# A change to a kernel

A Trainium2 kernel in Tile for eight cores. Each change is traced through the code before it is run; then its result is given, and at the end why.

## The inputs

From the reference program:

~~~python
D_MODEL = 1024
BATCH = 1
SEQ = 256
DEPTH = 1
CHUNK = 64
N_ATTN_HEADS = 8
HEAD_DIM = 64
D_ATTN = N_ATTN_HEADS * HEAD_DIM
LEFT_CHUNKS = 8
BAND = (LEFT_CHUNKS + 1) * CHUNK
REL_MAX = 128
REL_MIN = -(CHUNK - 1)
N_REL = REL_MAX - REL_MIN + 1
D_CONV = D_MODEL - D_ATTN
CONV_WIDTH = 31
D_MIX = D_ATTN + D_CONV
D_IN_COLS = 3 * D_ATTN + 2 * D_CONV
N_EXPERTS = 32
TOP_K = 4
D_EXPERT = D_MODEL
SWIGLU_ALPHA = 1.702
SWIGLU_LIMIT = 7.0
RMS_EPS = 1e-5
LN_EPS = 1e-5
kernel_name = "hymba_conformer_chunkattn_moe_block"
_drawn_inputs = setup_float32
def setup_float32(seed: int = 0) -> dict:
    key = jax.random.key(0)
    ks = jax.random.split(key, 20)
    f32 = jnp.float32
    L = DEPTH
    def nrm(k, shape, scale):
        return scale * jax.random.normal(k, shape, f32)
    return {
        "x": nrm(ks[0], (BATCH, SEQ, D_MODEL), 1.0),
        "norm_mix_g": 1.0 + nrm(ks[1], (L, D_MODEL), 0.02),
        "w_in": nrm(ks[2], (L, D_MODEL, D_IN_COLS), D_MODEL ** -0.5),
        "conv_dw_w": nrm(ks[3], (L, CONV_WIDTH, D_CONV), CONV_WIDTH ** -0.5),
        "conv_dw_b": nrm(ks[4], (L, D_CONV), 0.02),
        "conv_ln_g": 1.0 + nrm(ks[5], (L, D_CONV), 0.02),
        "conv_ln_b": nrm(ks[6], (L, D_CONV), 0.02),
        "rel_bias": nrm(ks[7], (L, N_ATTN_HEADS, N_REL), 0.1),
        "w_out": nrm(ks[8], (L, D_MIX, D_MODEL), D_MIX ** -0.5),
        "norm_ffn_g": 1.0 + nrm(ks[9], (L, D_MODEL), 0.02),
        "router_w": nrm(ks[10], (L, D_MODEL, N_EXPERTS), D_MODEL ** -0.5),
        "router_b": nrm(ks[11], (L, N_EXPERTS), 0.01),
        "exp_w_gate": nrm(ks[12], (L, N_EXPERTS, D_MODEL, D_EXPERT), D_MODEL ** -0.5),
        "exp_b_gate": nrm(ks[13], (L, N_EXPERTS, D_EXPERT), 0.02),
        "exp_w_up": nrm(ks[14], (L, N_EXPERTS, D_MODEL, D_EXPERT), D_MODEL ** -0.5),
        "exp_b_up": nrm(ks[15], (L, N_EXPERTS, D_EXPERT), 0.02),
        "exp_w_down": nrm(ks[16], (L, N_EXPERTS, D_EXPERT, D_MODEL), D_EXPERT ** -0.5),
        "exp_b_down": nrm(ks[17], (L, N_EXPERTS, D_MODEL), 0.02),
        "norm_final_g": 1.0 + nrm(ks[18], (D_MODEL,), 0.02),
    }
def setup_float32(seed=0):
    import zlib
    import numpy as np
    out = dict(_drawn_inputs(seed))
    spreads = {}
    factors = {'exp_b_gate': 6.565, 'exp_b_up': 8.0, 'exp_b_down': 6.317, 'norm_final_g': 2.904}
    for name, (base, spread) in spreads.items():
        noise = np.random.default_rng([zlib.crc32(name.encode()), seed]).standard_normal(out[name].shape)
        drawn = base * np.exp(spread * noise) if base else spread * noise
        out[name] = __import__('jax').numpy.asarray(drawn.astype(out[name].dtype))
    for name, factor in factors.items():
        out[name] = (out[name] * factor).astype(out[name].dtype)
    return out
def setup_inputs():
    return {k: jnp.asarray(v).astype(jnp.bfloat16) for k, v in setup_float32(0).items()}
~~~

## The kernel

This version passes the check below. Parts that the changes do not touch are left out, as marked.

~~~python
import concourse.bass as bass
import concourse.tile as tile
from concourse import mybir
ACT = mybir.ActivationFunctionType
OP = mybir.AluOpType
AX = mybir.AxisListType
BF = mybir.dt.bfloat16
F32 = mybir.dt.float32
F16 = mybir.dt.float16
GROUPS = [list(range(8))]
ALL = ("core_a", "core_b", "hbm")
CAP = 64
NE = 4
LIM = 7.0
def input_shard_spec():
    return {
        "w_in": (None, None, ALL),
        "conv_dw_w": (None, None, ALL),
        "conv_dw_b": (None, ALL),
        "conv_ln_g": (None, ALL),
        "conv_ln_b": (None, ALL),
        "rel_bias": (None, ALL, None),
# ... lines 23 to 29 left out
def kernel(tc: tile.TileContext, ins: dict, outs: list) -> None:
    nc = tc.nc
    out = outs[0]
    pe, dve, act, pool, sp = nc.tensor, nc.vector, nc.scalar, nc.gpsimd, nc.sync
    from contextlib import ExitStack
    with ExitStack() as stack:
        cst = stack.enter_context(tc.sbuf_pool(name="cst", bufs=1))
        wrk = stack.enter_context(tc.sbuf_pool(name="wrk", bufs=1))
# ... lines 38 to 40 left out
        dr = stack.enter_context(tc.tile_pool(name="dr", bufs=1, space=bass.MemoryType.DRAM))
        def bank(k, dt=F32, name=None):
            return ps.tile([128, 512 if dt == F32 else 1024], dt, tag=f"b{k}", name=name or f"bank{k}")
        def big(name, dt=BF):
            return c4.tile([128, 2112], dt, tag="c4", name=name)
        seq = tc.keep_in_program_order
        neghalf = cst.tile([128, 2], F32, name="neghalf")
        dve.memset(neghalf[:], -0.5)
        warm = cst.tile([128, 1], F32, name="warm")
# ... lines 50 to 54 left out
        onesb = cst.tile([128, 128], BF, name="onesb")
# ... lines 56 to 58 left out
        wi = wrk.tile([128, 8, 320], BF, tag="p5", name="wi")
        for i in range(4):
            sp.dma_start(out=wi[:, 2 * i:2 * i + 2, :], in_=w_in[:, 2 * i:2 * i + 2, :])
        wo = wrk.tile([128, 1024], BF, tag="p2d", name="wo")
        gm = wrk.tile([8, 128], BF, name="gm")
        cw = wrk.tile([32, 2, 64], BF, name="cw")
        Ed = dr.tile([1, 512], BF, name="Ed")
        Bm = wrk.tile([128, 256], BF, tag="Bm", name="Bm")
        rb_ = ins["rel_bias"][0, 0:1, :]
        def toeplitz(src, off, rows, cols):
            return bass.AP(src.tensor, src.offset + off, [[1, rows], [1, cols]])
        row = wrk.tile([1, 2432], BF, tag="row", name="row")
        R_FG, R_NG, R_LG, R_LB, R_RB, R_CB = 0, 1024, 2048, 2112, 2176, 2208
        ident = cst.tile([128, 128], BF, name="ident")
        identh = cst.tile([128, 128], F16, name="identh")
        identf = cst.tile([128, 128], F32, name="identf")
        pool.affine_select(out=identh[:], in_=onesb[:], compare_op=OP.is_equal, fill=0.0, base=0, pattern=[[-1, 128]], channel_multiplier=1)
        eps = cst.tile([128, 1], F32, name="eps")
# ... lines 77 to 82 left out
        bg = wrk.tile([128, 128], BF, name="bg")
        bu = wrk.tile([128, 128], BF, name="bu")
        dve.memset(bg[:], 0.0)
        dve.memset(bu[:], 0.0)
        flip = cst.tile([128, 128], BF, name="flip")
        pool.affine_select(out=flip[:], in_=onesb[:], compare_op=OP.is_equal, fill=0.0, base=-127, pattern=[[1, 128]], channel_multiplier=1)
        bdn = wrk.tile([NE, 1024], BF, tag="p2e", name="bdn")
        hc = wrk.tile([128, 288], F16, name="hc")
# ... lines 91 to 104 left out
        W = {}
        stream = []
        late = late_loads()
        def load_w(kind, e):
            t = wp.tile([128, 8, 1024], BF, tag="w", name=f"w_{kind}{e}")
# ... lines 110 to 116 left out
            for ks, fs in cuts:
                d = sp.dma_start(out=t[:, ks, fs], in_=src[:, ks, fs])
                back = 4
                if len(stream) >= back:
                    tc.add_manual_dep(d.ins, stream[-back].ins.name, mybir.DependencyInfo(mybir.DependencyClass.Sync, mybir.DependencyReason.DATA), reason="pace the stream")
# ... lines 122 to 126 left out
        ORDER = [(kind, e) for e in range(NE) for kind in "gu"] + [("d", e) for e in range(NE)]
        for kind, e in ORDER:
            load_w(kind, e)
        def heat(k, n):
            pj = bank(k, name="heat")
            for _ in range(n):
                seq(pe.matmul(pj[:, 0:512], lhsT=onesb[:], rhs=onesb[:].unsqueeze(1).to_broadcast([128, 4, 128]), start=True, stop=True))
        heat(7, 13)
        ss = wrk.tile([128, 4], F32, name="ss")
        junk = wrk.tile([128, 1024], BF, tag="p2a", name="junk")
        junk2 = wrk.tile([128, 1024], BF, tag="p2b", name="junk2")
# ... lines 138 to 141 left out
        ms = wrk.tile([128, 2], F32, name="ms")
        dve.tensor_tensor(out=ms[:], in0=ss[:, 0:2], in1=ss[:, 2:4], op=OP.add)
        dve.tensor_scalar(out=ms[:], in0=ms[:], scalar1=1.0 / 1024, scalar2=1e-5, op0=OP.mult, op1=OP.add)
        rs = wrk.tile([128, 2], F32, name="rs")
        seq(pool.tensor_tensor(out=rs[:], in0=ms[:], in1=neghalf[:], op=OP.pow))
# ... lines 147 to 152 left out
        seq(dve.tensor_copy(out=identf[:], in_=identh[:]))
        rwb = wrk.tile([128, 4, 64], BF, name="rwb")
        seq(pool.dma_start(out=row[0:1, R_FG:R_FG + 1024], in_=ins["norm_ffn_g"][0:1, :]))
        seq(pool.dma_start(out=row[0:1, R_NG:R_NG + 1024], in_=ins["norm_final_g"].rearrange("(o f) -> o f", o=1)))
        seq(pool.dma_start(out=row[0:1, R_RB:R_RB + 32], in_=ins["router_b"][0:1, :]))
        seq(pool.dma_start(out=rwb[:], in_=ins["router_w"][0].rearrange("(j m h) e -> m j (h e)", j=4, h=2)))
        utri = cst.tile([128, 128], BF, name="utri")
        pool.affine_select(out=utri[:], in_=onesb[:], compare_op=OP.is_gt, fill=0.0, base=0, pattern=[[1, 128]], channel_multiplier=-1)
        iotac = cst.tile([128, CAP], F32, name="iotac")
        pool.iota(iotac[:], pattern=[[1, CAP]], base=1, channel_multiplier=0, allow_small_or_imprecise_dtypes=True)
        pg = bank(6, BF)
        pe.transpose(pg[:, 0:8], gm[:], ident[0:8, 0:8])
        gT = wrk.tile([128, 8], F32, name="gT")
        act.copy(out=gT[:], in_=pg[:, 0:8])
        pw = bank(5, BF)
        pe.transpose(pw[:, 0:32], cw[:].rearrange("k s c -> k (s c)"), ident[0:32, 0:32])
        cwT = wrk.tile([128, 32], BF, name="cwT")
        act.mul(out=cwT[:], in_=pw[:, 0:32], mul=0.5)
        snd = big("snd", F16)
        pool.memset(snd[0:64, 0:2048], 0.0)
        hT = big("hT", F16)[:, 0:2048].rearrange("p (k n) -> p k n", k=8)
        for k in range(8):
# ... lines 175 to 177 left out
            if k % 2 == 0:
                seq(dve.tensor_scalar(out=hT[:, k, :], in0=pt[:, 0:256], scalar1=gT[:, k:k + 1], scalar2=None, op0=OP.mult))
            else:
                act.activation(out=hT[:, k, :], in_=pt[:, 0:256], func=ACT.Copy, scale=gT[:, k:k + 1])
        rcv = big("rcv", F16)
        for i, (c0, n) in enumerate(((0, 128), (128, 128), (256, 64))):
            pp = bank(4 + i)
            for k in range(8):
                if n == 128:
                    seq(pe.matmul(pp[:, 0:256], lhsT=wi[:, k, c0:c0 + n], rhs=hT[:, k, :], start=(k == 0), stop=(k == 7)))
                    continue
                for t in range(2):
                    seq(pe.matmul(pp[64 * t:64 * t + 64, 0:128], lhsT=wi[:, k, c0:c0 + n], rhs=hT[:, k, t * 128:(t + 1) * 128], start=(k == 0), stop=(k == 7),
                                  tile_position=(0, 64 * t), skip_group_check=True))
            if n == 64:
                for t in range(2):
                    seq(act.copy(out=snd[0:64, bass.ds((pid * 5 + 4) % 8 * 256 + t * 128, 128)], in_=pp[64 * t:64 * t + 64, 0:128]))
                continue
            for j in range(2):
                dst = snd[0:64, bass.ds((pid * 5 + (2 * i + j)) % 8 * 256, 256)]
                seq((dve.tensor_copy if i == 1 else act.copy)(out=dst, in_=pp[64 * j:64 * j + 64, 0:256]))
        with tc.collective(replica_groups=GROUPS, shared_outs=[rcv[0:64, 0:2048]], sems=1, stream="sp") as cc:
            inc = cc.remote_dma_broadcast_einops(rcv[0:64, 0:2048].rearrange("p (r f) -> p r f", r=8), snd[0:64, 0:2048].rearrange("p (r f) -> p r f", r=8),
                                                 remote_sem=cc.sems[0], rearrange="R p S f -> S p R f")
            cc.wait_inc(cc.sems[0], inc, acquire=[rcv[0:64, 0:2048]])
        id64 = wrk.tile([128, 64], BF, name="id64")
        with nc.allow_low_precision(reason="0/1 entries"):
            seq(dve.tensor_reduce(out=id64[:], in_=ident[:].rearrange("p (s c) -> p c s", s=2), axis=AX.X, op=OP.add))
        D = wrk.tile([128, 16, 64], BF, tag="p2c", name="D")
        seq(dve.tensor_tensor(out=D[:], in0=id64[:].unsqueeze(1).to_broadcast([128, 16, 64]),
                              in1=cwT[:].rearrange("p (u s) -> p u s", s=2)[:, :, 0:1].to_broadcast([128, 16, 64]), op=OP.mult))
        sel16 = wrk.tile([128, 16], BF, name="sel16")
        selT = wrk.tile([128, 2, 32], BF, name="selT")
        G32 = wrk.tile([128, 32], F32, name="G32")
        G = cst.tile([128, 4, 32], F32, name="G")
# ... lines 213 to 215 left out
        selown = wrk.tile([128, 2, 32], BF, name="selown")
# ... lines 217 to 219 left out
        for t in range(2):
            pool.tensor_copy(out=selT[:, t, t * 16:(t + 1) * 16], in_=sel16[:])
        seq(dve.tensor_reduce(out=G32[:], in_=identf[:].rearrange("p (j i) -> p i j", i=32), axis=AX.X, op=OP.add))
        pool.tensor_copy(out=G[:], in_=G32[:].unsqueeze(1).to_broadcast([128, 4, 32]))
        s32 = wrk.tile([32, 4], F32, name="s32")
        seq(dve.tensor_reduce(out=s32[:], in_=identf[0:32, 0:32].rearrange("p (r k) -> p k r", k=4), axis=AX.X, op=OP.add))
        seq(dve.tensor_scalar(out=s32[:], in0=s32[:], scalar1=1.0 / 512, scalar2=None, op0=OP.mult))
        selCB = wrk.tile([128, 2, 32], BF, name="selCB")
        with nc.allow_low_precision(reason="0/1 entries"):
            seq(dve.tensor_reduce(out=selCB[:], in_=ident[:].rearrange("p (s c i) -> p c i s", s=2, c=2), axis=AX.X, op=OP.add))
        def strip(i, lo=0, n=256):
            return rcv[0:64, bass.ds((pid + 8 * i) // 5 * 256 + lo, n)]
        pb = bank(0)
        for lo, n, src in ((0, 64, R_CB), (64, 64, R_LG), (128, 64, R_LB), (192, 32, R_RB)):
            pe.matmul(pb[:, lo:lo + n], lhsT=onesb[0:1, :], rhs=row[0:1, src:src + n], start=True, stop=True)
        qT = wrk.tile([64, 256], F16, tag="qT", name="qT")
        kT = wrk.tile([64, 256], F16, tag="kT", name="kT")
        seq(act.mul(out=qT[:], in_=strip(0), mul=0.125))
        seq(dve.tensor_copy(out=kT[:], in_=strip(1)))
        th = wrk.tile([64, 256], F32, tag="k1a", name="th")
        seq(act.activation(out=th[:], in_=strip(4), func=ACT.Tanh, scale=0.5))
        dve.scalar_tensor_tensor(out=hc[0:64, 30:286], in0=th[:], scalar=1.0, in1=strip(3), op0=OP.add, op1=OP.mult)
        dve.scalar_tensor_tensor(out=hc[64:128, 31:287], in0=th[:], scalar=1.0, in1=strip(3), op0=OP.add, op1=OP.mult)
        v = wrk.tile([128, 2, 64], F16, name="v")
# ... lines 244 to 248 left out
        psc = bank(7)
        for lo, q0, k0, b0 in ((0, 0, 0, 0), (128, 128, 0, 128), (256, 128, 128, 0)):
            pe.matmul(psc[:, lo:lo + 128], lhsT=qT[:, q0:q0 + 128], rhs=kT[:, k0:k0 + 128], start=True, stop=False)
            pe.matmul(psc[:, lo:lo + 128], lhsT=Bm[:, b0:b0 + 128], rhs=flip[:], start=False, stop=True)
        sc = psc
        nmx = wrk.tile([128, 2], F32, name="nmx")
        sm = wrk.tile([128, 2], F32, name="sm")
        P = wrk.tile([128, 384], F16, name="P")
        rsm = wrk.tile([128, 2], F32, name="rsm")
        for t, (lo, hi) in enumerate(((0, 128), (128, 384))):
            dve.tensor_reduce(out=nmx[:, t:t + 1], in_=sc[:, lo:hi], axis=AX.X, op=OP.max, negate=True)
            act.activation(out=P[:, lo:hi], in_=sc[:, lo:hi], func=ACT.Exp, bias=nmx[:, t:t + 1], accum_out=sm[:, t:t + 1])
        pcv = bank(4)
        for t in range(2):
            for u in range(16):
                c0 = 2 * u + t * 128
                pe.matmul(pcv[:, t * 64:(t + 1) * 64], lhsT=hc[:, c0:c0 + 128], rhs=D[:, u, :], start=(u == 0), stop=(u == 15))
        cbb = wrk.tile([128, 224], F32, name="cbb")
        act.copy(out=cbb[:, 0:64], in_=pb[:, 0:64])
        act.mul(out=cbb[:, 64:192], in_=pb[:, 64:192], mul=0.5)
        act.copy(out=cbb[:, 192:224], in_=pb[:, 192:224])
        def bc2(ap):
            return ap.unsqueeze(1).to_broadcast([128, 2, 64])
        cv = wrk.tile([128, 2, 64], F32, tag="cv", name="cv")
        dve.tensor_tensor(out=cv[:], in0=pcv[:, 0:128].rearrange("p (t c) -> p t c", t=2), in1=bc2(cbb[:, 0:64]), op=OP.add)
        cs = wrk.tile([128, 4], F32, name="cs")
        cq = wrk.tile([128, 2, 64], F32, tag="cq", name="cq")
        seq(dve.tensor_reduce(out=cs[:, 0:2], in_=cv[:], axis=AX.X, op=OP.add))
        seq(dve.tensor_tensor(out=cq[:], in0=cv[:], in1=cv[:], op=OP.mult))
        seq(dve.tensor_reduce(out=cs[:, 2:4], in_=cq[:], axis=AX.X, op=OP.add))
        pst = bank(6)
        seq(pe.transpose(pst[0:4, 0:128], cs[:], identf[:]))
        st = wrk.tile([4, 128], F32, name="st")
        seq(dve.tensor_copy(out=st[:], in_=pst[0:4, 0:128]))
        sta = wrk.tile([32, 128], F32, name="sta")
# ... lines 284 to 286 left out
        mix = wrk.tile([128, 2, 128], F16, name="mix")
# ... lines 288 to 290 left out
        PT = wrk.tile([128, 384], F16, name="PT")
        seq(dve.tensor_copy(out=PT[:], in_=ppt[:, 0:384]))
        seq(dve.reciprocal(out=rsm[:], in_=sm[:]))
        pav = bank(1)
        pe.matmul(pav[:, 0:64], lhsT=PT[:, 0:128], rhs=v[:, 0, :], start=True, stop=True)
        pe.matmul(pav[:, 64:128], lhsT=PT[:, 128:256], rhs=v[:, 0, :], start=True, stop=False)
        pe.matmul(pav[:, 64:128], lhsT=PT[:, 256:384], rhs=v[:, 1, :], start=False, stop=True)
        for t in range(2):
            act.activation(out=mix[:, t, 0:64], in_=pav[:, t * 64:(t + 1) * 64], func=ACT.Copy, scale=rsm[:, t:t + 1])
        gb = wrk.tile([128, 2, 64], F32, tag="gb", name="gb")
# ... lines 301 to 304 left out
        nmu = wrk.tile([128, 2], F32, name="nmu")
        dve.tensor_scalar(out=nmu[:], in0=pst2[:, 0:2], scalar1=-1.0, scalar2=None, op0=OP.mult)
        var = wrk.tile([128, 2], F32, name="var")
        seq(dve.tensor_tensor(out=var[:], in0=pst2[:, 0:2], in1=nmu[:], op=OP.mult))
        seq(dve.tensor_tensor(out=var[:], in0=var[:], in1=pst2[:, 2:4], op=OP.add))
        seq(dve.tensor_scalar(out=var[:], in0=var[:], scalar1=0.0, scalar2=1e-5, op0=OP.max, op1=OP.add))
        lrs = wrk.tile([128, 2], F32, name="lrs")
        seq(pool.tensor_tensor(out=lrs[:], in0=var[:], in1=neghalf[:], op=OP.pow))
        z = wrk.tile([128, 2, 64], F32, name="z")
        for t in range(2):
# ... lines 315 to 317 left out
        zt = wrk.tile([128, 2, 64], F32, tag="zt", name="zt")
# ... lines 319 to 321 left out
        for i, r in enumerate((R_FG, R_NG)):
            for j in range(4):
                seq(pe.matmul(pgl[32 * j:32 * j + 32, i * 256:(i + 1) * 256], lhsT=onesb[0:1, 0:32], rhs=row[0:1, r + j * 256:r + (j + 1) * 256],
                          start=True, stop=True, tile_position=(0, 32 * j), skip_group_check=True))
        gL = wrk.tile([128, 2, 256], F32, name="gL")
        act.copy(out=gL[:].rearrange("p i c -> p (i c)"), in_=pgl[:])
        px2 = bank(7, name="px2")
        for t in range(2):
            for j in range(4):
                seq(pe.matmul(px2[32 * j:32 * j + 32, 0:256], lhsT=selown[:, t, :], rhs=xt[:, t, j * 256:(j + 1) * 256],
                          start=(t == 0), stop=False, tile_position=(0, 32 * j), skip_group_check=True))
        pmt = bank(2, F16)
        for t in range(2):
            pe.transpose(pmt[:, t * 128:(t + 1) * 128], mix[:, t, :], identh[:])
        mixT = wrk.tile([128, 256], F16, name="mixT")
        act.copy(out=mixT[:], in_=pmt[:, 0:256])
        part = big("part1", F16)[:, 0:2048].rearrange("p (t f) -> p t f", t=2)
        for t in range(2):
            for h in range(2):
                po = bank(3 + 2 * t + h)
                pe.matmul(po[:], lhsT=mixT[:, t * 128:(t + 1) * 128], rhs=wo[:, h * 512:(h + 1) * 512], start=True, stop=True)
                (act.copy if h else dve.tensor_copy)(out=part[:, t, h * 512:(h + 1) * 512], in_=po[:])
        recv = big("recv1", F16)[:, 0:2048].rearrange("p (t f) -> p t f", t=2)
        with tc.collective(replica_groups=GROUPS, shared_outs=[recv], sems=1, stream="s1") as cc:
            inc = cc.remote_dma_broadcast_einops(recv, part, remote_sem=cc.sems[0], rearrange="R (S a) t f -> S (R a) t f")
            cc.wait_inc(cc.sems[0], inc, acquire=[recv])
        rw = wrk.tile([128, 4, 2, 32], F32, tag="rw", name="rw")
        pool.tensor_copy(out=rw[:].rearrange("m j h e -> m j (h e)"), in_=rwb[:])
        for t in range(2):
            for j in range(4):
                pe.matmul(px2[32 * j:32 * j + 32, 0:256], lhsT=selT[:, t, :], rhs=recv[:, t, j * 256:(j + 1) * 256],
                          start=False, stop=(t == 1), tile_position=(0, 32 * j), skip_group_check=True)
        tL = wrk.tile([128, 256], F32, tag="k1b", name="tL")
        dve.tensor_tensor(out=tL[:], in0=px2[:, 0:256], in1=gL[:, 0, :], op=OP.mult)
# ... lines 356 to 358 left out
        sq = wrk.tile([128, 256], F32, tag="sq", name="sq")
        s1x = wrk.tile([128, 1], F32, name="s1x")
        act.activation(out=sq[:], in_=px2[:, 0:256], func=ACT.Square, accum_out=s1x[:])
        tT = wrk.tile([128, 2, 4, 32], F32, tag="k1c", name="tT")
# ... lines 363 to 368 left out
        s2x = wrk.tile([128, 1], F32, name="s2x")
        dve.tensor_scalar(out=s2x[:], in0=psb[:, 0:1], scalar1=1.0 / 1024, scalar2=1e-5, op0=OP.mult, op1=OP.add)
        r2 = wrk.tile([128, 1], F32, name="r2")
        seq(pool.tensor_tensor(out=r2[:], in0=s2x[:], in1=neghalf[:, 0:1], op=OP.pow))
        lg = wrk.tile([32, 32], F32, name="lg")
        dve.scalar_tensor_tensor(out=lg[:], in0=plg[0:32, 0:32], scalar=r2[0:32, :], in1=cbb[0:32, 192:224], op0=OP.mult, op1=OP.add)
        call = wrk.tile([128, 2, 32], F32, name="call")
# ... lines 376 to 379 left out
        town = wrk.tile([32, 1024], BF, name="town")
        for j in range(4):
            sl = slice(32 * j, 32 * j + 32)
            if j % 2:
                act.activation(out=town[:, j * 256:(j + 1) * 256], in_=tL[sl, :], func=ACT.Copy, scale=r2[sl, :])
            else:
                dve.tensor_scalar(out=town[:, j * 256:(j + 1) * 256], in0=tL[sl, :], scalar1=r2[sl, :], scalar2=None, op0=OP.mult)
        tall = big("tall")[:, 0:2048].rearrange("p (t f) -> p t f", t=2)
        with tc.collective(replica_groups=GROUPS, shared_outs=[tall], sems=1, stream="s2") as cc:
# ... lines 389 to 391 left out
        xhi = wrk.tile([128, 256], BF, tag="qT", name="xhi")
        xhl = wrk.tile([128, 256], BF, tag="kT", name="xhl")
        act.copy(out=xhi[64:128, :], in_=px2[64:128, 0:256])
        act.copy(out=xhl[0:64, :], in_=xhi[64:128, :])
        dve.tensor_tensor(out=xhl[64:128, :], in0=px2[64:128, 0:256], in1=xhi[64:128, :], op=OP.subtract)
        gCB = [wrk.tile([32, 256], BF, tag=("gb", "zt")[i], name=f"gCB{i}") for i in range(2)]
        for i in range(2):
            act.copy(out=gCB[i][:], in_=gL[64 + 32 * i:96 + 32 * i, 1, :])
        heat(5, 6)
        mine = call[:, :, bass.ds(pid * NE, NE)]
        m8 = wrk.tile([128, 2, 8], F32, name="m8")
        mask = wrk.tile([128, 2, NE], BF, name="mask")
        for t in range(2):
            dve.max(out=m8[:, t, :], in_=call[:, t, :])
        for t in range(2):
            dve.tensor_scalar(out=mask[:, t, :], in0=mine[:, t, :], scalar1=m8[:, t, 3:4], scalar2=None, op0=OP.is_ge)
        ppos = bank(6)
        pe.matmul(ppos[:, 0:NE], lhsT=utri[:], rhs=mask[:, 0, :], start=True, stop=True)
        pe.matmul(ppos[:, NE:2 * NE], lhsT=utri[:], rhs=mask[:, 1, :], start=True, stop=False)
        pe.matmul(ppos[:, NE:2 * NE], lhsT=onesb[:], rhs=mask[:, 0, :], start=False, stop=True)
        for t in range(2):
            pe.matmul(ppos[0:1, 8:8 + NE], lhsT=onesb[:, 0:1], rhs=mask[:, t, :], start=(t == 0), stop=(t == 1))
        pos = wrk.tile([128, 2, NE], F32, name="pos")
        dve.scalar_tensor_tensor(out=pos[:], in0=ppos[:, 0:2 * NE].rearrange("p (t e) -> p t e", t=2), scalar=1.0, in1=mask[:], op0=OP.add, op1=OP.mult)
        cnt = wrk.tile([1, 8], mybir.dt.int32, name="cnt")
        act.copy(out=cnt[:, 0:NE], in_=ppos[0:1, 8:8 + NE])
        dve.tensor_reduce(out=cnt[:, NE:NE + 1], in_=ppos[0:1, 8:8 + NE], axis=AX.X, op=OP.max)
        S = wrk.tile([128, 2, NE, CAP], BF, name="S")
# ... lines 420 to 422 left out
        nm = wrk.tile([128, 2], F32, name="nm")
        es = wrk.tile([128, 2], F32, name="es")
        ex4 = wrk.tile([128, 2, 4], F32, name="ex4")
        ex = wrk.tile([128, 2, NE], F32, name="ex")
        comb = wrk.tile([128, 2, NE], F32, name="comb")
        combh = wrk.tile([128, 2, NE], BF, name="combh")
        dve.tensor_scalar(out=nm[:], in0=m8[:, :, 0], scalar1=-1.0, scalar2=None, op0=OP.mult)
        for t in range(2):
            act.activation(out=ex4[:, t, :], in_=m8[:, t, 0:4], func=ACT.Exp, bias=nm[:, t:t + 1], accum_out=es[:, t:t + 1])
            act.activation(out=ex[:, t, :], in_=mine[:, t, :], func=ACT.Exp, bias=nm[:, t:t + 1])
        dve.reciprocal(out=es[:], in_=es[:])
        for t in range(2):
            dve.scalar_tensor_tensor(out=comb[:, t, :], in0=ex[:, t, :], scalar=es[:, t:t + 1], in1=mask[:, t, :], op0=OP.mult, op1=OP.mult)
        dve.tensor_scalar(out=combh[:], in0=comb[:], scalar1=0.5, scalar2=None, op0=OP.mult)
        pcb = bank(5, BF)
        for t in range(2):
            pe.transpose(pcb[0:NE, t * 128:(t + 1) * 128], combh[:, t, :], ident[:])
        cbT = wrk.tile([NE, 256], BF, name="cbT")
        act.mul(out=cbT[:], in_=pcb[0:NE, 0:256], mul=2.0)
        Sw = wrk.tile([128, 2, NE, 2, CAP], BF, tag="p2d", name="Sw")
        for t in range(2):
            for d in range(2):
                pool.tensor_tensor(out=Sw[:, t, :, d, :], in0=S[:, t], in1=combh[:, t, :].unsqueeze(2).to_broadcast([128, NE, CAP]), op=OP.mult)
        xe = big("xe")[:, 0:2048].rearrange("p (k n) -> p k n", k=8)
        for kk in range(4):
            pgt = bank(kk)
            for k2 in range(2):
                k = 2 * kk + k2
                for t in range(2):
                    pe.matmul(pgt[:, k2 * 256:(k2 + 1) * 256], lhsT=tall[:, t, k * 128:(k + 1) * 128],
                              rhs=S[:, t].rearrange("p e c -> p (e c)"), start=(t == 0), stop=(t == 1))
            (act.copy if kk % 2 else dve.tensor_copy)(out=xe[:, 2 * kk:2 * kk + 2, :].rearrange("p k n -> p (k n)"), in_=pgt[:])
        ohot = wrk.tile([128, 32, CAP], BF, tag="p5", name="ohot")
        pool.tensor_copy(out=ohot[:], in_=ident[:, 0:32].unsqueeze(2).to_broadcast([128, 32, CAP]))
        SwT = wrk.tile([128, NE, 256], BF, name="SwT")
        def build_swt(e):
            pw_ = bank(6, BF)
            for t in range(2):
                pe.transpose(pw_[:, t * 128:(t + 1) * 128], Sw[:, t, e].rearrange("p d c -> p (d c)"), ident[:])
            act.copy(out=SwT[:, e, :], in_=pw_[:, 0:256])
        hid = {}
        accA = accC = accB = None
        def gate_up(e):
            pgu = []
            for kind, brows, bk in (("g", bg, 4), ("u", bu, 5)):
                p = bank(bk, name=f"p{kind}")
                w = W[kind, e]
                for f in range(8):
                    o = p[:, f * CAP:(f + 1) * CAP]
                    pe.matmul(o, lhsT=brows[:], rhs=ohot[:, e * 8 + f, :], start=True, stop=False)
                    for k in range(8):
                        pe.matmul(o, lhsT=w[:, k, f * 128:(f + 1) * 128], rhs=xe[:, k, e * CAP:(e + 1) * CAP],
                                  start=False, stop=(k == 7))
                pgu.append(p)
            g = wrk.tile([128, 512], F32, tag="p2a", name="g")
            dve.tensor_scalar(out=g[:], in0=pgu[0][:], scalar1=LIM, scalar2=None, op0=OP.min)
            t_ = wrk.tile([128, 512], F32, tag="p2b", name="t")
            act.activation(out=t_[:], in_=g[:], func=ACT.Tanh, scale=0.851)
            u = wrk.tile([128, 512], F32, tag="p2c", name="u")
            dve.tensor_scalar(out=u[:], in0=pgu[1][:], scalar1=LIM, scalar2=-LIM, op0=OP.min, op1=OP.max)
            dve.scalar_tensor_tensor(out=u[:], in0=u[:], scalar=1.0, in1=g[:], op0=OP.add, op1=OP.mult)
            h = wrk.tile([128, 8, CAP], BF, tag=f"hid{e}", name="hid")
            dve.scalar_tensor_tensor(out=h[:].rearrange("p f c -> p (f c)"), in0=t_[:], scalar=1.0, in1=u[:], op0=OP.add, op1=OP.mult)
            hid[e] = h
        def down(e):
            py = bank(5 if e % 2 == 0 else 4, name="py")
            w = W["d", e]
            for k in range(8):
                for h in range(2):
                    pe.matmul(py[64 * h:64 * h + 64, :], lhsT=hid[e][:, k, :], rhs=w[:, k, h * 512:(h + 1) * 512],
                              start=(k == 0), stop=(k == 7), tile_position=(0, 64 * h), skip_group_check=True)
                if 8 * e + k >= 16:
                    for h in range(1):
                        seq(pe.matmul(px2[:, 256:512], lhsT=onesb[:], rhs=w[:, k, h * 512:h * 512 + 256], start=False, stop=True, skip_group_check=True))
            y = wrk.tile([128, 512], BF, tag=f"y{e % 2}", name="y")
            dve.tensor_copy(out=y[:, 0:256], in_=py[:, 0:256])
            act.copy(out=y[:, 256:512], in_=py[:, 256:512])
            return y
        def combine(e, y):
            for t in range(2):
                ts = slice(t * 128, (t + 1) * 128)
                seq(pe.matmul(accA[t][:], lhsT=SwT[0:64, e, ts], rhs=y[0:64, :], start=False, stop=False, skip_group_check=True))
                pe.matmul(accC[:, t * 256:(t + 1) * 256], lhsT=SwT[64:128, e, ts], rhs=y[64:128, 0:256], start=False, stop=False, skip_group_check=True)
                pe.matmul(accB[t][:, 0:256], lhsT=SwT[64:128, e, ts], rhs=y[64:128, 256:512], start=False, stop=False, skip_group_check=True)
        parts = [big("partA")[:, 0:1024].rearrange("p (t f) -> p t f", t=2),
                 wrk.tile([128, 2, 256], BF, tag="rw", name="partC")[:], wrk.tile([128, 2, 256], BF, name="partB")[:]]
        yz = [wrk.tile([128, 256], BF, name=f"yz{i}") for i in range(2)]
        for i in range(2):
            pool.memset(yz[i][:], 0.0)
        hidS = wrk.tile([128, 2, 256], BF, name="hidS")
        def scatter_hidden():
            e = NE - 1
            ph = bank(5, BF)
            for k in range(2):
                pe.transpose(ph[0:64, k * 128:(k + 1) * 128], hid[e][:, 6 + k, :], ident[:])
            hT3 = wrk.tile([64, 256], BF, tag="k1a", name="hT3")
            dve.tensor_copy(out=hT3[:], in_=ph[0:64, 0:256])
            pq = bank(5)
            for k in range(2):
                pe.matmul(pq[:, k * 256:(k + 1) * 256], lhsT=hT3[:, k * 128:(k + 1) * 128], rhs=SwT[0:64, e, :], start=True, stop=True)
            dve.tensor_copy(out=hidS[:].rearrange("p k n -> p (k n)"), in_=pq[:])
        def down_q(q, k0=0, k1=8):
            e = NE - 1
            w = W["d", e]
            if k0 == 0:
                pyq[:] = [bank(b, name="pyq") for b in ((0, 1) if q == 3 else (5, 4))]
            for k in range(k0, k1):
                for h in range(2):
                    c0 = q * 256 + h * 128
                    mm = pe.matmul(pyq[h][64 * h:64 * h + 64, 0:128], lhsT=hid[e][:, k, :], rhs=w[:, k, c0:c0 + 128],
                                   start=(k == 0), stop=(k == (5 if q == 3 else 7)), tile_position=(0, 64 * h), skip_group_check=True)
                    if k == k0:
                        seq(mm)
        def evac_q(q):
            y = yz[q % 2]
            seq(dve.tensor_copy(out=y[0:64, 0:128], in_=pyq[0][0:64, 0:128]))
            seq(act.copy(out=y[64:128, 128:256], in_=pyq[1][64:128, 0:128]))
        pyq = []
        def direct():
            for k in range(2):
                for t in range(2):
                    seq(pe.matmul(accB[t][:, 0:256], lhsT=hidS[:, k, t * 128:(t + 1) * 128], rhs=W["d", NE - 1][:, 6 + k, 768:1024],
                                  start=False, stop=True, skip_group_check=True))
        def acc_of(q, t):
            return accA[t][:, q * 256:(q + 1) * 256] if q < 2 else accC[:, t * 256:(t + 1) * 256] if q == 2 else accB[t][:, 0:256]
        def combine_q(q):
            for t in range(2):
                seq(pe.matmul(acc_of(q, t), lhsT=SwT[:, NE - 1, t * 128:(t + 1) * 128], rhs=yz[q % 2][:], start=False, stop=True, skip_group_check=True))
        REST = 256 - CAP
        blocks = [(b, min(128, REST - b)) for b in range(0, REST, 128)]
        def overflow():
            iox = wrk.tile([128, REST], F32, tag="k1a", name="iox")
            pool.iota(iox[:], pattern=[[1, REST]], base=CAP + 1, channel_multiplier=0, allow_small_or_imprecise_dtypes=True)
            wx = {kind: wp.tile([128, 8, 1024], BF, tag="w", name=f"wx_{kind}") for kind in "gud"}
            S2 = wrk.tile([128, 2, REST], BF, tag="k1b", name="S2")
            S2T = wrk.tile([128, len(blocks), 256], BF, tag="k1c", name="S2T")
            xe2 = big("xe2")[:, 0:8 * REST].rearrange("p (k n) -> p k n", k=8)
            h2 = wrk.tile([128, 8, REST], BF, tag="row", name="h2")
            y2 = wrk.tile([128, len(blocks), 1024], BF, tag="p5", name="y2")
            g = wrk.tile([128, REST], F32, tag="p2b", name="g2")
            t_ = wrk.tile([128, REST], F32, tag="p2c", name="t2")
            u = wrk.tile([128, REST], F32, tag="p2d", name="u2")
            def columns(f):
                e = col[0]
                pgu = []
                for kind, brows, bk in (("g", bg, 4), ("u", bu, 5)):
                    p = bank(bk)
                    pe.matmul(p[:, 0:REST], lhsT=brows[:], rhs=ident[:, bass.ds(e * 8 + f, 1)].to_broadcast([128, REST]), start=True, stop=False)
                    for k in range(8):
                        pe.matmul(p[:, 0:REST], lhsT=wx[kind][:, k, bass.ds(f * 128, 128)], rhs=xe2[:, k, :], start=False, stop=(k == 7))
                    pgu.append(p)
                dve.tensor_scalar(out=g[:], in0=pgu[0][:, 0:REST], scalar1=LIM, scalar2=None, op0=OP.min)
                act.activation(out=t_[:], in_=g[:], func=ACT.Tanh, scale=0.851)
                dve.tensor_scalar(out=u[:], in0=pgu[1][:, 0:REST], scalar1=LIM, scalar2=-LIM, op0=OP.min, op1=OP.max)
                dve.scalar_tensor_tensor(out=u[:], in0=u[:], scalar=1.0, in1=g[:], op0=OP.add, op1=OP.mult)
                dve.scalar_tensor_tensor(out=h2[:, bass.ds(f, 1), :].rearrange("p o c -> p (o c)"), in0=t_[:], scalar=1.0, in1=u[:], op0=OP.add, op1=OP.mult)
            col = [None]
            with tc.For_i(0, NE, 1) as e:
                col[0] = e
                count = nc.values_load(cnt[0:1, bass.ds(e, 1)], engines=engines, min_val=0, max_val=256)
                with tc.If(count > CAP):
                    for kind, name in (("g", "exp_w_gate"), ("u", "exp_w_up"), ("d", "exp_w_down")):
                        pool.dma_start(out=wx[kind][:], in_=ins[name][0, bass.ds(e, 1)].rearrange("o (k p) f -> p (o k) f", p=128))
                    for t in range(2):
                        dve.tensor_scalar(out=S2[:, t, :], in0=iox[:], scalar1=pos[:, t, bass.ds(e, 1)], scalar2=None, op0=OP.is_equal)
                    for k in range(8):
                        px = bank(5)
                        for t in range(2):
                            pe.matmul(px[:, 0:REST], lhsT=tall[:, t, k * 128:(k + 1) * 128], rhs=S2[:, t, :], start=(t == 0), stop=(t == 1))
                        dve.tensor_copy(out=xe2[:, k, :], in_=px[:, 0:REST])
                    for t in range(2):
                        dve.tensor_scalar(out=S2[:, t, :], in0=S2[:, t, :], scalar1=comb[:, t, bass.ds(e, 1)], scalar2=0.5, op0=OP.mult, op1=OP.mult)
                    for i, (b0, n) in enumerate(blocks):
                        pw_ = bank(5, BF)
                        for t in range(2):
                            pe.transpose(pw_[0:n, t * 128:(t + 1) * 128], S2[:, t, b0:b0 + n], ident[:])
                        act.copy(out=S2T[0:n, i, :], in_=pw_[0:n, 0:256])
                    with tc.For_i(0, 8, 2) as f:
                        columns(f)
                        columns(f + 1)
                    for i, (b0, n) in enumerate(blocks):
                        for h in range(2):
                            py = bank(4)
                            for k in range(8):
                                pe.matmul(py[0:n, :], lhsT=h2[:, k, b0:b0 + n], rhs=wx["d"][:, k, h * 512:(h + 1) * 512], start=(k == 0), stop=(k == 7))
                            act.copy(out=y2[0:n, i, h * 512:(h + 1) * 512], in_=py[0:n, :])
                        for t in range(2):
                            sel = S2T[0:n, i, t * 128:(t + 1) * 128]
                            for o, c0, m in ((accA[t][:], 0, 512), (accC[:, t * 256:(t + 1) * 256], 512, 256), (accB[t][:, 0:256], 768, 256)):
                                pe.matmul(o, lhsT=sel, rhs=y2[0:n, i, c0:c0 + m], start=False, stop=False, skip_group_check=True)
        for e in range(NE):
            build_swt(e)
        for e in range(NE):
            gate_up(e)
        accA = [bank(0, name="accA0"), bank(1, name="accA1")]
        accC = bank(2, name="accC")
        accB = [bank(3, name="accB0"), bank(6, name="accB1")]
        for t in range(2):
            cl = cbT[:, t * 128:(t + 1) * 128]
            for o, c0, n, first in ((accA[t][:], 0, 512, True), (accC[:, t * 256:(t + 1) * 256], 512, 256, t == 0), (accB[t][:, 0:256], 768, 256, True)):
                seq(pe.matmul(o, lhsT=cl, rhs=bdn[:, c0:c0 + n], start=first, stop=False, skip_group_check=True))
        engines = [mybir.EngineType.PE, mybir.EngineType.DVE, mybir.EngineType.Activation, mybir.EngineType.Pool, mybir.EngineType.SP]
        fullest = nc.values_load(cnt[0:1, NE:NE + 1], engines=engines, min_val=0, max_val=256)
        with tc.If(fullest > CAP):
            overflow()
        act.activation(out=warm[:], in_=hid[NE - 1][:, 0, 0:1], func=ACT.Sqrt, scale=0.0, bias=eps[:])
        y = down(0)
        scatter_hidden()
        for e in range(1, NE - 1):
            y2 = down(e)
            combine(e - 1, y)
            y = y2
        down_q(0)
        evac_q(0)
        combine(NE - 2, y)
        down_q(1)
        evac_q(1)
        combine_q(0)
        combine_q(1)
        for t in range(2):
            seq((act.copy if t else dve.tensor_copy)(out=parts[0][:, t, :], in_=accA[t][:]))
        down_q(2)
        evac_q(2)
        down_q(3, 0, 4)
        combine_q(2)
        down_q(3, 4, 6)
        evac_q(3)
        seq(act.copy(out=parts[1].rearrange("p t f -> p (t f)"), in_=accC[:]))
        direct()
        combine_q(3)
        for t in range(2):
            seq((act.copy if t else dve.tensor_copy)(out=parts[2][:, t, :], in_=accB[t][:, 0:256]))
        triggers = []
        def in_turn(tr):
            if triggers:
                tc.add_manual_dep(tr.ins, triggers[-1].ins.name, mybir.DependencyInfo(mybir.DependencyClass.NoSync, mybir.DependencyReason.DATA), reason="exchanges in turn")
            triggers.append(tr)
        recvs = [big("recvA")[:, 0:1024].rearrange("p (t f) -> p t f", t=2),
                 wrk.tile([128, 2, 256], BF, tag="k1b", name="recvC")[:], wrk.tile([128, 2, 256], BF, tag="k1c", name="recvB")[:]]
        ev = big("every")[:, 0:2048].rearrange("p (t f) -> p t f", t=2)
        rse = wrk.tile([128, 2, 1], F32, name="rse")
        s1 = wrk.tile([64, 3], F32, name="s1")
        sq3 = wrk.tile([64, 256], F32, tag="sq", name="sq3")
        x3g = [wrk.tile([64, 256], BF, tag="Bm", name="x3A"), wrk.tile([32, 256], BF, tag="cv", name="x3C"), wrk.tile([32, 256], BF, tag="cq", name="x3B")]
        def reduce_scatter(n):
            with tc.collective(replica_groups=GROUPS, shared_outs=[recvs[n]], sems=1, stream=f"rs{n}") as cc:
                inc = cc.remote_dma_broadcast_einops(recvs[n], parts[n], remote_sem=cc.sems[0], rearrange="R (S a) t f -> S (R a) t f")
                in_turn(cc.last_trigger)
                cc.wait_inc(cc.sems[0], inc, acquire=[recvs[n]])
        def add_up(pt, n):
            for t in range(2):
                for j in range(2 if n == 0 else 1):
                    seq(pe.matmul(pt[32 * j:32 * j + 32, 0:256], lhsT=selT[:, t, :], rhs=recvs[n][:, t, j * 256:(j + 1) * 256],
                                  start=False, stop=(t == 1), tile_position=(0, 32 * j), skip_group_check=True))
        def gather(n):
            j0, nj = ((0, 2), (2, 1), (3, 1))[n]
            evh = ev[:, :, j0 * 256:(j0 + nj) * 256]
            with tc.collective(replica_groups=GROUPS, shared_outs=[evh], sems=1, stream=f"ag{n}") as cc:
                inc = 0
                for j in range(nj):
                    inc += cc.remote_dma_broadcast_einops(ev[:, :, (j0 + j) * 256:(j0 + j + 1) * 256], x3g[n][32 * j:32 * j + 32, :], remote_sem=cc.sems[0],
                                                          repeat="R (t a) f -> S (R a) t f", sizes={"t": 2})
                    in_turn(cc.last_trigger)
                cc.wait_inc(cc.sems[0], inc, acquire=[evh])
        pss = bank(1, name="pss")
        ms3 = wrk.tile([32, 2], F32, name="ms3")
        std = wrk.tile([32, 1], F32, name="std")
        rst = wrk.tile([32, 1], F32, name="rst")
# ... lines 691 to 693 left out
        seq(dve.tensor_tensor(out=x3g[0][:], in0=px2[0:64, 0:256], in1=gL[0:64, 1, :], op=OP.mult))
        seq(act.activation(out=sq3[:], in_=px2[0:64, 0:256], func=ACT.Square, accum_out=s1[:, 0:1]))
        gather(0)
        pxC, pxB = bank(5, name="pxC"), bank(4, name="pxB")
        for i, p in enumerate((pxC, pxB)):
            seq(pe.matmul(p[0:32, 0:256], lhsT=selCB[:, i, :], rhs=xhl[:], start=True, stop=False, skip_group_check=True))
        pxB2 = bank(0, name="pxB2")
        seq(pe.matmul(pxB2[0:32, 0:256], lhsT=selCB[:, 1, :], rhs=xhl[:], start=True, stop=False, skip_group_check=True))
        add_up(pxC, 1)
        seq(act.activation(out=sq3[0:32, :], in_=pxC[0:32, 0:256], func=ACT.Square, accum_out=s1[0:32, 1:2]))
        seq(pe.matmul(pss[0:32, 0:1], lhsT=G[0:64, 0, :], rhs=s1[:, 0:1], start=True, stop=True))
        seq(dve.tensor_scalar(out=ms3[:, 0:1], in0=pss[0:32, 0:1], scalar1=1.0 / 1024, scalar2=1e-5, op0=OP.mult, op1=OP.add))
        seq(dve.scalar_tensor_tensor(out=ms3[:, 1:2], in0=s1[0:32, 1:2], scalar=1.0 / 1024, in1=ms3[:, 0:1], op0=OP.mult, op1=OP.add))
        seq(dve.tensor_tensor(out=x3g[1][:], in0=pxC[0:32, 0:256], in1=gCB[0][:], op=OP.mult))
        gather(1)
        add_up(pxB, 2)
        add_up(pxB2, 2)
        seq(act.activation(out=sq3[0:32, :], in_=pxB[0:32, 0:256], func=ACT.Square, accum_out=s1[0:32, 2:3]))
        seq(dve.tensor_tensor(out=x3g[2][:], in0=pxB2[0:32, 0:256], in1=gCB[1][:], op=OP.mult))
        gather(2)
        seq(act.activation(out=std[:], in_=s1[0:32, 2:3], func=ACT.Sqrt, scale=1.0 / 1024, bias=ms3[:, 1:2]))
        seq(dve.reciprocal(out=rst[:], in_=std[:]))
        with tc.collective(replica_groups=GROUPS, shared_outs=[rse[:]], sems=1, stream="agr") as cc:
            inc = cc.remote_dma_broadcast_einops(rse[:], rst[:], remote_sem=cc.sems[0], repeat="R (t a) f -> S (R a) t f", sizes={"t": 2})
            in_turn(cc.last_trigger)
            cc.wait_inc(cc.sems[0], inc, acquire=[rse[:]])
        fin = [wrk.tile([128, 1024], BF, tag=f"p2{chr(97 + t)}", name=f"fin{t}") for t in range(2)]
        for t in range(2):
            for h, eng in ((0, sp), (1, act)):
                sl = slice(h * 512, (h + 1) * 512)
                dve.tensor_scalar(out=fin[t][:, sl], in0=ev[:, t, sl], scalar1=rse[:, t, :], scalar2=None, op0=OP.mult)
                eng.dma_start(out=out[0, t * 128:(t + 1) * 128, sl], in_=fin[t][:, sl])
~~~

## The check

Each version is built for the chip and then run in the instruction-level simulator with its race detector on. The run must end, and the outputs must be finite and agree with the reference within bounds. A version can fail by a data race, a semaphore race, a deadlock, NaN or inf, wrong values, a read of memory that it has not written, or a refusal by the build. The simulator fills memory that was never written with NaN and refuses most reads of bytes that still belong to an earlier tile. Tile gives a tile its slot at its first write; tiles of one tag take their slots in the order in which the code first writes them, while other ready work may be reordered; a deadlock over slots is found when the kernel is built.

## Change 1, to the kernel above

~~~diff
--- before.py
+++ after.py
@@ -506,9 +506,7 @@
                 pe.matmul(accB[t][:, 0:256], lhsT=SwT[64:128, e, ts], rhs=y[64:128, 256:512], start=False, stop=False, skip_group_check=True)
         parts = [big("partA")[:, 0:1024].rearrange("p (t f) -> p t f", t=2),
                  wrk.tile([128, 2, 256], BF, tag="rw", name="partC")[:], wrk.tile([128, 2, 256], BF, name="partB")[:]]
-        yz = [wrk.tile([128, 256], BF, name=f"yz{i}") for i in range(2)]
-        for i in range(2):
-            pool.memset(yz[i][:], 0.0)
+        yq = [wrk.tile([128, 128], BF, name=f"yq{i}") for i in range(2)]
         hidS = wrk.tile([128, 2, 256], BF, name="hidS")
         def scatter_hidden():
             e = NE - 1
@@ -525,18 +523,16 @@
             e = NE - 1
             w = W["d", e]
             if k0 == 0:
-                pyq[:] = [bank(b, name="pyq") for b in ((0, 1) if q == 3 else (5, 4))]
+                pyq[:] = [bank(5 if q % 2 == 0 else 4, name="pyq")]
             for k in range(k0, k1):
                 for h in range(2):
                     c0 = q * 256 + h * 128
-                    mm = pe.matmul(pyq[h][64 * h:64 * h + 64, 0:128], lhsT=hid[e][:, k, :], rhs=w[:, k, c0:c0 + 128],
+                    mm = pe.matmul(pyq[0][64 * h:64 * h + 64, 0:128], lhsT=hid[e][:, k, :], rhs=w[:, k, c0:c0 + 128],
                                    start=(k == 0), stop=(k == (5 if q == 3 else 7)), tile_position=(0, 64 * h), skip_group_check=True)
                     if k == k0:
                         seq(mm)
         def evac_q(q):
-            y = yz[q % 2]
-            seq(dve.tensor_copy(out=y[0:64, 0:128], in_=pyq[0][0:64, 0:128]))
-            seq(act.copy(out=y[64:128, 128:256], in_=pyq[1][64:128, 0:128]))
+            seq((act.copy if q == 2 and False else dve.tensor_copy)(out=yq[q % 2][:], in_=pyq[0][:, 0:128]))
         pyq = []
         def direct():
             for k in range(2):
@@ -547,7 +543,10 @@
             return accA[t][:, q * 256:(q + 1) * 256] if q < 2 else accC[:, t * 256:(t + 1) * 256] if q == 2 else accB[t][:, 0:256]
         def combine_q(q):
             for t in range(2):
-                seq(pe.matmul(acc_of(q, t), lhsT=SwT[:, NE - 1, t * 128:(t + 1) * 128], rhs=yz[q % 2][:], start=False, stop=True, skip_group_check=True))
+                for h in range(2):
+                    sl = slice(64 * h, 64 * h + 64)
+                    seq(pe.matmul(acc_of(q, t)[:, h * 128:(h + 1) * 128], lhsT=SwT[sl, NE - 1, t * 128:(t + 1) * 128], rhs=yq[q % 2][sl, :],
+                                  start=False, stop=True, tile_position=(64 * h, 0), skip_group_check=True))
         REST = 256 - CAP
         blocks = [(b, min(128, REST - b)) for b in range(0, REST, 128)]
         def overflow():
@@ -645,9 +644,9 @@
         evac_q(2)
         down_q(3, 0, 4)
         combine_q(2)
+        seq(act.copy(out=parts[1].rearrange("p t f -> p (t f)"), in_=accC[:]))
         down_q(3, 4, 6)
         evac_q(3)
-        seq(act.copy(out=parts[1].rearrange("p t f -> p (t f)"), in_=accC[:]))
         direct()
         combine_q(3)
         for t in range(2):
~~~

### Trace

1. The hunks in order.
 - Hunk 1: the two `yz` tiles, [128, 256] BF each and zeroed by `pool.memset`, go. Two `yq` tiles of [128, 128] BF come, with no memset.
 - Hunk 2: `down_q` takes one bank, `5 if q % 2 == 0 else 4`, instead of a pair. Both halves write `pyq[0]` at columns 0:128, h=0 on partitions 0:64 and h=1 on 64:128. `evac_q` becomes one `[128, 128]` copy on `dve`.
 - Hunk 3: `combine_q` issues two K=64 matmuls per t, each with N=128 and `tile_position=(64 * h, 0)`, into column halves of `acc_of(q, t)`.
 - Hunk 4: the copy of `accC` to `parts[1]` moves ahead of `down_q(3, 4, 6)`.

2. Is every byte of `yq` written before it is read? `evac_q` writes `yq[q % 2][:]`, all 128 partitions and all 128 columns. `combine_q(q)` reads `yq[q % 2][sl, :]` for partitions 0:64 and 64:128. The old zero blocks existed because a K=128 product over `yz` needed zeros off the diagonal; no read now touches such a block. The full-tile copy answers the question.

3. Slots of `yq`: q=0 writes yq0, q=1 writes yq1, q=2 rewrites yq0, q=3 rewrites yq1. `combine_q(0)` and `combine_q(1)` are written before `evac_q(2)`. Tile tracks the write-after-read on yq0, and `combine_q(2)` precedes the write of yq1 by `evac_q(3)` while `combine_q(1)` is earlier still. The expression `act.copy if q == 2 and False else dve.tensor_copy` always selects `dve`. Nothing is open here.

4. Does the single bank in `down_q` lose sums? For q=0, bank 5 holds h=0 at `pyq[0][0:64, 0:128]` with column tile 0, and h=1 at `pyq[0][64:128, 0:128]` with column tile 64. Both have K=128. At k=0 each sets `start=True`. The Trainium skill's PSUM page says that a first matmul clears the bits of the bank only on the quadrants it writes: quadrants 0-1 for h=0, quadrants 2-3 for h=1. So the start of h=1 leaves the bits of h=0 alone. The same page allows different column tiles to access one bank on disjoint partitions at once. At the middle trip k=4 both add; at k=7 (k=5 for q=3) both stop.

5. Can the bank rotation block? Bank 5 is last held by the `py` of `down(2)`, whose readers are the two copies into `y`, issued before `down_q(0)`. Bank 4 was held by `down(1)`. Then q=0 uses 5, q=1 uses 4, q=2 uses 5 after `evac_q(0)`, and q=3 uses 4 after `evac_q(1)`. For q=3, k 0..3 come first, then `combine_q(2)`, then k 4..5; the list `pyq` is rebound only at `k0 == 0`, so k=4 finds the bank 4 tile. `evac_q(2)` has already been traced before that rebinding. Later `pxC` takes 5 and `pxB` takes 4, after `evac_q(2)` and `evac_q(3)`. No wait runs backwards.

6. Do the values in `combine_q` agree? For q=0, t=0, h=0: `SwT[0:64, 3, 0:128]` times `yq[0][0:64, :]` goes to `accA[0][:, 0:128]`. For h=1: `SwT[64:128, 3, 0:128]` times `yq[0][64:128, :]` goes to `accA[0][:, 128:256]`. `Sw` is written for d in 0, 1 with the same values, so `SwT` repeats its 64 slots at partitions 64:128. `down_q` placed output columns c0 = 0 and 128 on the two partition halves, so the arithmetic is right. The operands begin at partitions 0 and 64, matching `tile_position`, and `start=False` adds onto bits set by the `bdn` matmuls.

7. What about two row tiles into one bank? The two instructions just traced are neighbours on TensorE, held in program order by `seq`:
 - h=0: array rows 0-63, output bank 0 (`accA[0]`), partitions 0-127, columns 0:128.
 - h=1: array rows 64-127, output bank 0, partitions 0-127, columns 128:256.
 The columns are disjoint, but bank and quadrants are the same. The skill's PSUM page states that different row tiles cannot access one PSUM bank at the same time, that software must order them, and that 4 or more fp32 columns per matmul raised a collision error; here there are 128. The TensorE page describes row tiles on distinct row groups running concurrently, with starts about 4 ns apart.

8. Does anything order them? They share no operand bytes, and their start partitions, 0 and 64, put them on separate row groups. `seq` and Tile's tracking of a bank give two TensorE instructions queue order only, and that suffices except across row tiles. There is no semaphore wait between h=0 and h=1, nor can a slot release intervene, since both write the same live tile. In-order start and finish does not stop their writes from overlapping, so this question stays open as a failure.

9. Did the code before the change meet the same case? In `combine`, `accA[t]` takes only `SwT[0:64]`, while `accC` and `accB[t]` take only `SwT[64:128]`. Consecutive row tiles therefore land in different banks. The removed `combine_q` used all 128 rows of `SwT` with the zero-padded `yz`, so one full-height matmul covered both halves. The removed zeros were what kept two row tiles out of a bank.

10. The remaining trips repeat it. q=1, t=1 puts both row tiles in bank 1 at columns 256:384 and 384:512. q=2 puts four matmuls into bank 2 (`accC`), alternating row tiles 0, 64, 0, 64. q=3 uses banks 3 and 6.

11. Moved copy: after `combine_q(2)`, no printed line writes `accC`; `direct` and `combine_q(3)` write `accB`. The `act.copy` into `parts[1]` reads finished sums, and bank 2 is not touched by `down_q(3, 4, 6)` in bank 4.

12. Weighing: data coverage, accumulation bits, bank rotation and the moved copy hold. The left-out lines do not decide this. The fault met first is expected in `combine_q(0)` at t=0, h=1: a row-64 matmul into bank 0 beside an unfinished row-0 matmul into that bank, on every schedule because `seq` fixes only their order and no wait stands between them. The forecast is a PSUM bank conflict between unordered TensorE writes, reported as a race.

Verdict before the run: it fails with a data race (chance of passing: 9 in 100).

### Result

The version failed with a data race.

~~~text
concourse.bass_interp.WorkerRaceCondition: Worker process crashed during simulation: 1 (exit code 1), 2 (exit code 1), 3 (exit code 1), 4 (exit code 1), 5 (exit code 1), 6 (exit code 1), 7 (exit code 1), 8 (exit code 1)
Worker 1 raised bass_rust.PsumBankConflict: PSUM bank conflict (core 0): PE WRITE(accA0_1382) and the earlier PE WRITE(accA0_1382) both use PSUM bank 3, partitions 0-31, and nothing orders them: the earlier instruction is PE instruction #1759 and engine PE is only synchronized with PE instructions through #1713. PSUM collision: two Tensor Engine matmuls from different row tiles (stationary operands at SBUF partitions 0 and 64, tiling mode 64x128) write the same PSUM bank quadrant (partitions 0-127 and 0-127) without ordering. The PE array runs different row tiles of one tiling mode concurrentl [cut]
Prior Instruction I-1741 :  PE Matmult wait:S[DVE_88]>=125 out=[dt.float32@accA0_1382_set:[[512, 128], [1, 128]]] in=[dt.bfloat16@yq0_743_set:[[128, 64], [1, 128]], dt.bfloat16@SwT_739_set+768:[[1024, 64], [1, 128]]] start_tensor_calc=False stop_tensor_calc=True tile_size=(64, 128) tile_position=(0, 0) ldweights=False  layer=timed_kernel
Current Instruction I-1742 :  PE Matmult out=[dt.float32@accA0_1382_set+128:[[512, 128], [1, 128]]] in=[dt.bfloat16@yq0_743_set+8192:[[128, 64], [1, 128]], dt.bfloat16@SwT_739_set+66304:[[1024, 64], [1, 128]]] start_tensor_calc=False stop_tensor_calc=True tile_size=(64, 128) tile_position=(64, 0) ldweights=False  layer=timed_kernel
Prior Instruction Traceback:
File "kernel.py", line 639, in kernel
combine_q(0)
File "kernel.py", line 548, in combine_q
seq(pe.matmul(acc_of(q, t)[:, h * 128:(h + 1) * 128], lhsT=SwT[sl, NE - 1, t * 128:(t + 1) * 128], rhs=yq[q % 2][sl, :],
~~~

## Trying a fix

Steps 7 and 8 found it: I-1741 and I-1742 are `combine_q(0)`, t=0, h=0 and h=1, writing `accA0_1382` at columns 0 and 128 from partitions 0 and 64. #1759 lies beyond synchronized #1713. Full-height stationary operands, zero in the other half, remove the row tiles for every q.

~~~diff
--- before.py
+++ after.py
@@ -456,9 +456,16 @@
         pool.tensor_copy(out=ohot[:], in_=ident[:, 0:32].unsqueeze(2).to_broadcast([128, 32, CAP]))
         SwT = wrk.tile([128, NE, 256], BF, name="SwT")
+        SwZ = wrk.tile([128, 256], BF, name="SwZ")
+        pool.memset(SwT[64:128, NE - 1, :], 0.0)
+        pool.memset(SwZ[0:64, :], 0.0)
         def build_swt(e):
             pw_ = bank(6, BF)
             for t in range(2):
                 pe.transpose(pw_[:, t * 128:(t + 1) * 128], Sw[:, t, e].rearrange("p d c -> p (d c)"), ident[:])
-            act.copy(out=SwT[:, e, :], in_=pw_[:, 0:256])
+            if e < NE - 1:
+                act.copy(out=SwT[:, e, :], in_=pw_[:, 0:256])
+            else:
+                act.copy(out=SwT[0:64, e, :], in_=pw_[0:64, 0:256])
+                act.copy(out=SwZ[64:128, :], in_=pw_[64:128, 0:256])
         hid = {}
         accA = accC = accB = None
@@ -545,7 +552,7 @@
             for t in range(2):
                 for h in range(2):
-                    sl = slice(64 * h, 64 * h + 64)
-                    seq(pe.matmul(acc_of(q, t)[:, h * 128:(h + 1) * 128], lhsT=SwT[sl, NE - 1, t * 128:(t + 1) * 128], rhs=yq[q % 2][sl, :],
-                                  start=False, stop=True, tile_position=(64 * h, 0), skip_group_check=True))
+                    sel = (SwZ[:] if h else SwT[:, NE - 1, :])[:, t * 128:(t + 1) * 128]
+                    seq(pe.matmul(acc_of(q, t)[:, h * 128:(h + 1) * 128], lhsT=sel, rhs=yq[q % 2][:],
+                                  start=False, stop=True, skip_group_check=True))
         REST = 256 - CAP
         blocks = [(b, min(128, REST - b)) for b in range(0, REST, 128)]
~~~

Both halves now use all 128 rows, as the old `combine_q` did, so queue order suffices; zeros cancel the unwanted half of `yq`, and `scatter_hidden` still reads valid `SwT[0:64]`. The two `yq` tiles and `SwZ` take 512 + 512 bytes per partition, exactly what `yz` took. The remaining risk is a second fault hidden in the single-bank rotation or the moved `accC` copy, both traced as sound, or a left-out line that touches those banks. A pass is likely. Chance of passing: 88 in 100.

The patched version passed the check.

The run confirms that the patched version passes with the single-bank `down_q`, the one-copy `evac_q` and the moved `accC` copy in place; none of these hunks was tested alone, and the patched version was not run on a chip. The patch cures the fault. It gives up the two row tiles and brings zeros back: two memsets return, and `build_swt(3)` takes two copies. The printed code shows no other place to mend.

## Why change 1 failed

The deciding rule is in the message and on the Trainium skill's PSUM page: different row tiles of one tiling mode may not write one bank and quadrant unordered, and queue order on TensorE does not order them. Before the change, the full height of the `combine_q` matmul protected these lines. The hazard is one of the chip too: the page measured a collision error at 4 or more fp32 columns per matmul, and here there are 128.

The trace in hindsight. Steps 7 and 8 decided it, and both hold. The message confirms the very pair that step 12 named. Step 7's "output bank 0 (`accA[0]`)" is the tag `b0`; the message gives physical bank 3 for that tile, and the mapping is not printed. Step 12's "every schedule" goes further than one run shows. The failing run settles that `seq` does not count as ordering between row tiles. It stopped at the first pair, so the repeats of step 10 for q=1 to q=3 were not reached. The patched version passed with the bank rotation of step 5 and the moved copy of step 11 unchanged, which agrees with both steps. It also bears out the half placement of step 6, since the outputs now agree with the reference.

To carry over. When a full-height matmul is split into row tiles, check that no two different row tiles of one tiling mode write the same PSUM bank and quadrant unless a wait or an explicit drain puts the second after the first has finished: disjoint columns and program order on TensorE do not separate them.
